# A change to a kernel

A Trainium2 kernel in raw Bass. Each change is traced through the code before it is run; then its result is given, and at the end why.

## The inputs

From the reference program:

~~~python
D_MODEL = 1024
BATCH = 1
SEQ = 256
DEPTH = 2
N_META = 16
N_EVEN = (DEPTH + 1) // 2
N_ODD = DEPTH // 2
EPS = 1e-5
D_SSD = D_MODEL // 2
SSD_HEADDIM = 64
SSD_HEADS = D_SSD // SSD_HEADDIM
SSD_GROUPS = 2
SSD_STATE = 128
SSD_CONV = 5
SSD_CHUNK = 128
SSD_CONV_DIM = D_SSD + 2 * SSD_GROUPS * SSD_STATE
D_DIFF = D_MODEL // 2
DIFF_HEADDIM = 64
DIFF_HEADS = D_DIFF // (2 * DIFF_HEADDIM)
ROPE_THETA = 500000.0
ROPE_DIM = DIFF_HEADDIM // 4
Q_BLOCK = 128
IN_AB = D_SSD + SSD_CONV_DIM + 2 * SSD_HEADS + 3 * D_DIFF
D_HYENA = D_MODEL
HYENA_SHORT = 3
HYENA_BANDS = 16
HYENA_EMB = 2 * HYENA_BANDS + 1
HYENA_FILTER_WIDTH = 64
HYENA_SHIFT = 0.05
HYENA_TARGET = 1e-2
HYENA_FAST_DECAY = 0.3
HYENA_SLOW_DECAY = 1.5
D_FF = 2816
N_EXPERTS = 8
TOP_K = 2
D_FF_EXPERT = 3584
kernel_name = 'hybrid_ssd_diffattn_hyena_moe_encoder'
F32 = jnp.float32
~~~

The reference program's inputs, by name, type and shape:

~~~text
x: float32 [1, 256, 1024]
meta_tokens: float32 [16, 1024]
norm_mix_even: float32 [1, 1024]
w_in_ab: float32 [1, 1024, 3088]
ssd_conv_w: float32 [1, 5, 1024]
ssd_conv_b: float32 [1, 1024]
ssd_a_log: float32 [1, 2, 8]
ssd_dt_bias: float32 [1, 2, 8]
ssd_d: float32 [1, 2, 8]
ssd_norm_w: float32 [1, 512]
diff_lambda: float32 [1, 4, 64]
diff_subln_w: float32 [1, 128]
w_out_ab: float32 [1, 1024, 1024]
norm_ffn_even: float32 [1, 1024]
ffn_w_gate: float32 [1, 1024, 2816]
ffn_w_up: float32 [1, 1024, 2816]
ffn_w_down: float32 [1, 2816, 1024]
norm_mix_odd: float32 [1, 1024]
hy_w_in: float32 [1, 1024, 3072]
hy_b_in: float32 [1, 3072]
hy_conv_w: float32 [1, 3, 3072]
hy_conv_b: float32 [1, 3072]
hy_f_w1: float32 [1, 33, 64]
hy_f_b1: float32 [1, 64]
hy_f_w2: float32 [1, 64, 64]
hy_f_b2: float32 [1, 64]
hy_f_w3: float32 [1, 64, 64]
hy_f_b3: float32 [1, 64]
hy_f_w4: float32 [1, 64, 2048]
hy_f_freq: float32 [1, 3, 64]
hy_skip: float32 [1, 1024]
hy_w_out: float32 [1, 1024, 1024]
hy_b_out: float32 [1, 1024]
norm_ffn_odd: float32 [1, 1024]
moe_router: float32 [1, 1024, 8]
moe_w_gate: float32 [1, 8, 1024, 3584]
moe_w_up: float32 [1, 8, 1024, 3584]
moe_w_down: float32 [1, 8, 3584, 1024]
final_norm: float32 [1024]
~~~

## The kernel

This version passes the check below. Parts that the changes do not touch are left out, as marked.

~~~python
from contextlib import ExitStack
import math
import numpy as np
import concourse.bass as bass
from concourse import mybir
F32 = mybir.dt.float32
F32R = mybir.dt.float32r
BF16 = mybir.dt.bfloat16
I32 = mybir.dt.int32
ALU = mybir.AluOpType
ACT = mybir.ActivationFunctionType
AX = mybir.AxisListType
P = 128
D = 1024
KT = D // P
SEQ = 256
META = 16
# ... lines 18 to 28 left out
NE = 8
# ... lines 30 to 32 left out
SLOT = 11 * 256
GROUP = 32
GROUPS = 3
CAP = GROUP * GROUPS
WIDE = 512
SIDE = WIDE // 4
MAIN = WIDE - SIDE
# ... lines 40 to 46 stand in the diff
LAMBDA_INIT = 0.8 - 0.6 * math.exp(-0.3 * 0)
TWO_PI_A = 6.28125
TWO_PI_B = 2.0 * math.pi - TWO_PI_A
ROUND = 12582912.0
C_NME, C_CW, C_CB, C_SNW, C_SUB, C_NFE, C_NMO, C_BIN, C_SKIP, C_BOUT, C_A = 0, 8, 48, 56, 60, 61, 69, 77, 101, 109, 117
C_HCW, C_HCB, C_NFO, C_FIN, C_B = 128, 200, 224, 232, 240
C_FV = 256
K_SIZES = [("ident", P), ("perm", P), ("cos", T), ("sin", T), ("uf", 3 * T), ("ub", 3 * T), ("cf", 2 * HALF), ("sf", 2 * HALF),
           ("ck", HALF), ("sk", HALF), ("ci", 2 * SEQ), ("si", 2 * SEQ), ("wc", KT * 2 * META), ("us", 2 * SEQ), ("iota", CAP), ("tri", NE * NE),
           ("nth", LATER * NE), ("expert", LATER * NE)]
K_AT = {}
# ... lines 58 to 63 left out
def shape_constants():
    f32 = np.float32
    c = np.zeros((P, K_ALL), f32)
    def put(name, a):
        at, n = K_AT[name]
# ... lines 69 to 77 left out
    pos = np.arange(T, dtype=f32)
# ... lines 79 to 122 left out
class Steps:
    def __init__(self, eng, chain):
        self.eng, self.chain, self.count, self.i, self.per = eng, chain, {}, None, {}
    def __call__(self, ins, sem=None):
        sem = self.chain if sem is None else sem
        ins.then_inc(sem, 1)
        n = self.count[id(sem)] = self.count.get(id(sem), 0) + 1
        self.eng.wait_ge(sem, n if self.i is None or id(sem) not in self.per else self.per[id(sem)] * self.i + n)
# ... lines 131 to 133 left out
        self.i, self.per = i, {id(s): k for s, k in per}
        self.start = dict(self.count)
    def end(self, times):
# ... lines 137 to 142 left out
    def add(group, first, n=1):
# ... lines 144 to 220 left out
ORDER = tile_order()
NUMBER = {key: n for n, key in enumerate(ORDER)}
CREDIT = {"gate": 4, "up": 4}
def trunk(nc, A, out):
    ctx = ExitStack()
    with ctx:
        sems = {}
        def sem(name):
            if name not in sems:
                sems[name] = ctx.enter_context(nc.semaphore(name))
            return sems[name]
# ... lines 232 to 238 left out
        ps = [ctx.enter_context(nc.psum_tensor(f"ps{i}", [P, 512], F32)) for i in range(8)]
        bank = [ps[(len(ORDER) + b) % 8] for b in range(8)]
# ... lines 241 to 275 left out
        unit = [raw[:, r, :] for r in range(12)] + [raw_ring[:, r, SLOT - 2048:SLOT] for r in range(2)]
        xg = sb("xg", [P, BATCH, KT, CAP])
        SEL = sb("SEL", [P, 2, BATCH, CAP], F32R)
        rt = sb("rt", [P, 640])
        SELT = sb("SELT", [P, SEQ], F32R)
        gcur = sb("gcur", [P, 2])
        gslot = sb("gslot", [P, 1])
        esg = sb("esg", [P, MAIN])
        eh = sb("eh", [P, MAIN])
        ehT = sb("ehT", [P, 2, 4, GROUPS, GROUP])
        GATHER = (6, 7, 2, 3)
        ye = ktab[:, K_FIRST + 2 * D:K_FIRST + 3 * D]
        NI = ITEMS + 1
        place, gatev = rt[:, 384:384 + 2 * NI], rt[:, 416:416 + 2 * NI]
        xw = [ktab[:, K_FIRST + 3 * D + SEQ * k:K_FIRST + 3 * D + SEQ * (k + 1)] for k in range(KT)]
        assert K_FIRST + 3 * D + SEQ * KT <= K_AT["us"][0]
        rs = rt[:, 632:634]
        osb2 = xn[:].rearrange("p k t -> p (k t)")[:, 0:2 * D].rearrange("p (t d) -> p t d", t=2)
        final_w, final_sq = (ktab[:, K_FIRST + (3 + i) * D:K_FIRST + (4 + i) * D] for i in range(2))
        def const(name, *dims):
            at, n = K_AT[name]
            a = ktab[:, at:at + n]
# ... lines 298 to 301 left out
        CK, SK, CI, SI, US, WC = const("ck", 2), const("sk", 2), const("ci", 2), const("si", 2), const("us", 2), const("wc", KT)
# ... lines 303 to 305 left out
        def area(at, a, b=None, c=None):
            n = a * (b or 1) * (c or 1)
            assert at + n <= arena_n, (at, n)
# ... lines 309 to 341 left out
        KE = KR = area(0, 2, D)
        KO = KI = area(2048, 2, D)
# ... lines 344 to 363 left out
        ytmp = area(22032, 2, SEQ)
        def ready(eng, group, k):
            n = NUMBER[(group, k)]
            eng.wait_ge(sem("tile_ready"), n + 1)
# ... lines 368 to 381 stand in the diff
            return PER_ITEM * i + (p + 1 - len(ABSENT))
        def unit_in(p):
            return sem(f"unit_in{p % UNITS}")
        def arrivals(i, p):
            return 16 * (PER_ITEM // UNITS) * i + 16 * (p // UNITS + 1 - (p % UNITS in ABSENT))
# ... lines 387 to 426 left out
        moe = {n: A[n] for n in ("moe_w_gate", "moe_w_up", "moe_w_down")}
        @block.sync
        def _(sp):
            for tt in range(2):
                sp.dma_start(xtok[:, tt, :], A["x"][0, tt * P:(tt + 1) * P, :]).then_inc(sem(f"x{tt}_in"), 16)
            sp.dma_start(prow[C_NME:C_NME + KT, 0, :], A["norm_mix_even"].rearrange("e (t p) -> (e t) p", p=P)).then_inc(sem("nme_in"), 16)
            for n, (src, k) in enumerate(stream[0:2]):
                sp.dma_start(slot(n, k), src).then_inc(slot_in[n % RING], 16)
            rows = [(0, C_CW, A["ssd_conv_w"].rearrange("e k (t p) -> (e k t) p", p=P)),
# ... lines 436 to 451 left out
            for which, at, src in rows:
                sp.dma_start(prow[at:at + src.shape[0], which, :], src).then_inc(sem("param_in"), 16)
            for k, name in enumerate(("hy_f_b1", "hy_f_b2", "hy_f_b3")):
                sp.dma_start(prow[k:k + 1, 2, 0:64], A[name]).then_inc(sem("param_in"), 16)
            sp.dma_start(prow[3:6, 2, 0:64], A["hy_f_freq"][0]).then_inc(sem("param_in"), 16)
            assert len(rows) + 4 == 24
            for n, (src, k) in enumerate(stream):
                if n < 2:
                    continue
                if n >= RING:
                    sp.wait_ge(sem("tile_ready"), NUMBER[last_tile(n - RING)] + 1)
                if n == B_DN + 4:
                    sp.dma_start(ktab[:, K_FIRST:K_FIRST + 2 * D].rearrange("p (a b) -> p a b", a=2), A["k_window"][:, 0:2, :]).then_inc(sem("filter_in"), 16)
                    sp.dma_start(win[2], A["k_window"][:, 2, :]).then_inc(sem("filter_in"), 16)
                    sp.wait_ge(sem("xn2_ready"), KT)
                    sp.dma_start(fw4[0:64, :], A["hy_f_w4"][0]).then_inc(sem("filter_in"), 16)
                sp.dma_start(slot(n, k), src).then_inc(slot_in[n % RING], 16)
            sp.wait_ge(sem("hyena_done"), 1)
            def free(i, p):
                if isinstance(i, int) and i == 0:
                    if p < UNITS or p - UNITS in ABSENT:
                        return
# ... lines 474 to 521 stand in the diff
            with sp.If(more > 0):
                with sp.Fori(0, more) as j:
                    e = sp.value_load(tab[0:1, bass.ds(j + 2, 1)], min_val=0, max_val=NE - 1)
                    later(j + NE, e)
            for tt in range(2):
                for half, name in enumerate(("out_ready_dve", "out_ready_act")):
                    sp.wait_ge(sem(name), tt + 1)
                    c = slice(512 * half, 512 * half + 512)
                    sp.dma_start(out[0, tt * P:(tt + 1) * P, c], osb2[:, tt, c]).then_inc(sem("out_done"), 16)
            sp.wait_ge(sem("out_done"), 64)
# ... lines 532 to 581 left out
        def _(act):
# ... lines 583 to 635 left out
            def ssd_silu(j):
                act.wait_ge(sem("conv_ready"), j + 1)
                a(nc.scalar.activation(xbc[:, j, :], convt[:, j % 2, :], ACT.Silu), sem("xbc_ready"))
# ... lines 639 to 689 left out
            for step in range(4):
                for h in (2 * step, 2 * step + 1):
                    if step >= 2:
                        act.wait_ge(sem("tile_ready"), NUMBER[("y", step - 2)] + 1)
# ... lines 694 to 741 left out
            def ring_high(n, i=0, k=KT):
                act.wait_ge(slot_in[n % RING], 16 * (n // RING + 1) + 16 * i)
                nc.scalar.activation(high_of(n, k), ring[:, n % RING, 0:256 * k], ACT.Copy).then_inc(sem("ring_high"), 1)
# ... lines 745 to 756 left out
            def gate(i, b):
                act.wait_ge(used("gate"), 4 * i + b + 1 + CREDIT["gate"])
                a(nc.scalar.activation(sg[:, b, :], sg[:, b, :], ACT.Silu), sem("silu_ready"))
            def gate_and_up(i, c, k):
# ... lines 761 to 763 left out
                act.wait_ge(sem("tile_ready"), 8 * i + base + 4 * c + 4)
# ... lines 765 to 773 left out
            act.wait_ge(sem("tile_ready"), NUMBER[("up", FFT - 1)] + 1)
            ring_high(B_DN + 1, 0, 11)
            for d in range(8):
                if d % 2 == 0:
                    act.wait_ge(sem("half_done"), d // 2 + 1)
                else:
                    act.wait_ge(sem("tile_ready"), NUMBER[("down", d)] + 1)
# ... lines 781 to 798 left out
            def spectrum(k):
                part, half = k // 2, k % 2
                dst = KR if part < 2 else KI
                copy("kspec", k, dst[:, part % 2, 512 * half:512 * half + 512], P, slice(0, 512))
            for m in range(12):
                if m + 2 < 12:
                    act.wait_ge(sem("tile_ready"), NUMBER[("hy", 2 * m + 1)] + 1)
# ... lines 806 to 819 left out
                if m >= 10:
                    half = m - 10
                    for tt in range(3):
                        copy("vx", 3 * half + tt, vtok[tt][:, 512 * half:512 * half + 512], P, slice(0, 512))
            sqrt_table()
            for k in range(KT):
                squares("ho", "squares4", k, slice(META, T))
            t = ready(act, "ss4", 0)
            a(nc.scalar.activation(rs, t[:, 0:2], ACT.Sqrt, bias=eps[:, 0:1], scale=1.0 / D), sem("row_root"))
            act.wait_ge(sem("row_rstd"), 1)
            for half, group in enumerate(("xk", "xm")):
                for tt in range(2):
                    a(nc.scalar.activation(xtk_hi[:, tt, 512 * half:512 * half + 512], ready(act, group, tt)[:, :], ACT.Identity, scale=rs[:, tt:tt + 1]),
# ... lines 833 to 844 stand in the diff
                    nc.scalar.activation(xg[:, 0:width, d, :], bank[GATHER[d % 4]][:, 0:width * CAP].rearrange("p (e c) -> p e c", e=width),
                                         ACT.Copy).then_inc(sem("xg_even"), 1)
            def result(i, p):
                act.wait_ge(sem("unit_used"), consumed(i, p))
                for half in range(2):
                    nc.scalar.activation(ye[0:64, 512 * half:512 * half + MAIN], bank[4 + half][0:64, 0:MAIN], ACT.Copy).then_inc(sem("ye_main"), 1)
                act.wait_ge(sem("selt_ready"), 2 * i)
                for half in range(2):
                    c = slice(512 * half, 512 * half + 512)
                    act.wait_ge(sem("ye_main"), 2 * i + (half - 1))
                    act.wait_ge(sem("ye_side"), 8 * i + (4 * half - 4))
# ... lines 856 to 868 stand in the diff
            item(0, True)
            with act.Fori(1, BATCH) as i:
                item(i)
# ... lines 872 to 885 stand in the diff
                with act.Fori(0, more) as j:
                    later(j + NE, j)
            sqrt_table()
            for half in range(2):
                for tt in range(2):
# ... lines 891 to 893 left out
                    nc.scalar.activation(final_sq[:, 0:512], bank[2 * half + tt][:, :], ACT.Square,
# ... lines 895 to 900 left out
            for tt in range(2):
                c = slice(512, 1024)
                nc.scalar.activation(osb2[:, tt, c], osb2[:, tt, c], ACT.Identity, scale=rstd[:, tt:tt + 1]).then_inc(sem("out_ready_act"), 1)
        @block.vector
        def _(dve):
# ... lines 906 to 1027 left out
            def combine(item, k, dst, exps):
# ... lines 1029 to 1034 left out
                mult_add(dst, pk[:, 1, :], stat[:, k1, 3:4], pk[:, 0, :], sem("a_ready"))
# ... lines 1036 to 1085 left out
            def weighted_low(k, col, s="xn2_ready", first=0):
                dve.wait_ge(sem("xn_high"), first + k + 1)
# ... lines 1088 to 1098 left out
            V.memset(crd[:, 2:3], 0.0).then_inc(used("gate"), CREDIT["gate"])
# ... lines 1100 to 1103 left out
            def scaled_gate(i, b):
                n = base_gate + 4 * (b // 2) + b % 2
                dve.wait_ge(sem("tile_ready"), 8 * i + n + 1)
                v(V.tensor_tensor(sg[:, b, :], ps[n % 8][:, 0:T], rstd[:], ALU.mult), used("gate"))
            base = NUMBER[("up", 0)]
            def up(i, b):
                n = base + 4 * (b // 2) + b % 2
                dve.wait_ge(sem("silu_ready"), 4 * i + b + 1)
                dve.wait_ge(sem("tile_ready"), 8 * i + n + 1)
# ... lines 1113 to 1125 left out
            with dve.Fori(0, 5) as i:
                v.loop(i, [(used("gate"), 4), (used("up"), 4), (sem("dve_chain"), 4), (sem("ffh_ready"), 4)])
# ... lines 1128 to 1141 left out
                        v(V.tensor_tensor(hT[:, j, :], hT[:, j, :], ffp[:, j % 2, :], ALU.add), used("down"))
# ... lines 1143 to 1175 left out
            for m in range(12):
# ... lines 1177 to 1199 left out
                if m == 8:
                    v(V.tensor_tensor(hyc[:, 8:16, :], hyc[:, 8:16, :], hyc[:, 0:8, :], ALU.mult), sem("v_ready"))
                    for dst, op in ((v_plus, ALU.add), (v_minus, ALU.subtract)):
                        v(V.tensor_copy(dst, hyc[:, 8:16, META:META + P]))
                        v(V.tensor_tensor(dst[:, :, 1:META + 1], hyc[:, 8:16, META + 1:2 * META + 1], hyc[:, 8:16, META - 1::-1], op), sem("v_ready"))
# ... lines 1205 to 1219 left out
            for j in range(8):
# ... lines 1221 to 1226 left out
                v(V.tensor_tensor(xn[:, j, 0:SEQ], ytmp[:, 1, :], hyc[:, 16 + j, META:T], ALU.mult), sem("yh_ready"))
# ... lines 1228 to 1252 left out
            v(V.reciprocal(rs, rs), sem("row_rstd"))
# ... lines 1254 to 1257 left out
            def select_batch(b):
                for tt in range(2):
                    mine = place[:, NI * tt + BATCH * b:NI * tt + BATCH * b + BATCH].rearrange("p (e a) -> p e a", a=1).to_broadcast([P, BATCH, CAP])
                    each = iota.rearrange("p (a c) -> p a c", a=1).to_broadcast([P, BATCH, CAP])
                    V.tensor_tensor(SEL[:, tt, :, :], each, mine, ALU.is_equal).then_inc(sem("sel_ready"), 1)
            def select(i):
                for tt in range(2):
                    V.tensor_scalar(SEL[:, tt, 0, :], iota, column(place, tt, i), None, ALU.is_equal).then_inc(sem("sel_ready"), 1)
# ... lines 1266 to 1280 left out
            v(V.tensor_scalar(flag, t[:, 16:24], float(CAP) + 0.5, None, ALU.is_gt))
            v(V.tensor_scalar(over, t[:, 16:24], 2.0 * CAP + 0.5, None, ALU.is_gt), used("pos"))
# ... lines 1283 to 1290 left out
                v(V.reciprocal(m1[:, 4:6], m1[:, 2:4]))
                v(V.tensor_tensor(gate3[:, :, 0:NE], by_tok(ex), over_e(m1[:, 4:6]), ALU.mult))
            nth_at = rt[:, 456:464]
            hit, turn_no, prod3 = (rt[:, 464 + LATER * NE * q:464 + LATER * NE * (q + 1)] for q in range(3))
# ... lines 1295 to 1311 stand in the diff
                    for g in range(4):
                        src = eh[GROUP * g:GROUP * g + GROUP, :].rearrange("p (b c) -> p b c", b=GROUPS)[:, :, GROUP * q:GROUP * q + GROUP]
                        V.transpose(ehT[GROUP * q:GROUP * q + GROUP, s % 2, g, :, :], src).then_inc(sem("ehT_ready"), 1)
            def gathered(before, width):
                for d in range(1, KT, 2):
                    dve.wait_ge(sem("gather_ready"), before + d + 1)
                    V.tensor_copy(xg[:, 0:width, d, :], bank[GATHER[d % 4]][:, 0:width * CAP].rearrange("p (e c) -> p e c", e=width)).then_inc(sem("xg_odd"), 1)
            def result(i, p):
                dve.wait_ge(sem("unit_used"), consumed(i, p))
                for half in range(2):
                    for g in range(2):
                        V.tensor_copy(ye[GROUP * g:GROUP * g + GROUP, 512 * half + MAIN:512 * half + WIDE],
                                      bank[4 + half][GROUP * g + 64:GROUP * g + 96, 0:SIDE]).then_inc(sem("ye_side"), 1)
                    V.tensor_copy(ye[64:CAP, 512 * half:512 * half + 256], bank[4 + half][64:CAP, SIDE:MAIN]).then_inc(sem("ye_side"), 1)
                    V.tensor_copy(ye[64:CAP, 512 * half + 256:512 * half + WIDE], bank[4 + half][CAP:P, SIDE:MAIN]).then_inc(sem("ye_side"), 1)
                dve.wait_ge(sem("ye_side"), 8 * i)
                for half in range(2):
                    c = slice(512 * half, 512 * half + 512)
                    dve.wait_ge(sem("ye_high"), 2 * i + (half - 1))
                    V.scalar_tensor_tensor(out=ye_lo[0:CAP, c], in0=ye[0:CAP, c], scalar=gslot[0:CAP, 0:1], in1=ye_hi[0:CAP, c].bitcast(F32),
                                           op0=ALU.mult, op1=ALU.subtract).then_inc(sem("ye_split"), 1)
# ... lines 1333 to 1339 stand in the diff
                v(V.tensor_tensor(nth_at, nth_at, flag, ALU.subtract))
                v(V.tensor_tensor(turn3, nth, over_k(nth_at), ALU.subtract))
                v(V.tensor_tensor(hit3, turn3, over_k(flag), ALU.is_lt))
                v(V.tensor_scalar(prod3, turn3, -0.5, None, ALU.is_gt))
# ... lines 1344 to 1348 left out
                v(V.tensor_scalar(turn3, turn3, -float(CAP), -float(CAP), ALU.mult, ALU.add))
                for tt in range(2):
                    v(V.tensor_tensor(prod3, turn3, over_k(place[:, NI * tt:NI * tt + NE]), ALU.add))
                    v(V.tensor_tensor(prod3, prod3, hit3, ALU.mult))
                    v(V.tensor_reduce(place3[:, tt, NE:ITEMS], prod3, AX.X, ALU.add))
                    v(V.tensor_tensor(prod3, hit3, over_k(gatev[:, NI * tt:NI * tt + NE]), ALU.mult))
# ... lines 1355 to 1362 stand in the diff
                            select_batch(1)
                        else:
# ... lines 1365 to 1372 stand in the diff
                    turn_hidden(i, s, first)
            gathered(0, BATCH)
            gates()
            later_table()
            item(0, True)
            with dve.Fori(1, BATCH - 1) as i:
                item(i)
            item(BATCH - 1, then="batch", between=lambda: gathered(KT, BATCH))
# ... lines 1381 to 1387 stand in the diff
                gathered(KT * j + 2 * KT, 1)
                for s in range(STAGES):
                    if s == 5:
# ... lines 1391 to 1399 stand in the diff
                    later(j + NE, j)
            dve.wait_ge(sem("final_w_in"), 16)
            for half in range(2):
                c = slice(512 * half, 512 * half + 512)
                for tt in (1, 0):
# ... lines 1405 to 1407 left out
                    V.tensor_tensor(osb2[:, tt, c], bank[2 * half + tt][:, :], final_w[:, c], ALU.mult).then_inc(sem("final_xn"), 1)
# ... lines 1409 to 1417 left out
        def _(pe):
# ... lines 1419 to 1427 left out
            def close(ins):
                ins.then_inc(sem("tile_ready"), 1)
            def mm(o, l, r, start=True, stop=True):
                return nc.tensor.matmul(o, l, r, start=start, stop=stop)
# ... lines 1432 to 1440 left out
            def turn(o, src, n=P):
                return nc.tensor.transpose(o, src, ident[0:n, 0:n])
# ... lines 1443 to 1568 left out
                    o = open_tile("at", 3 * h + kt)
# ... lines 1570 to 1573 left out
            def values(h):
                o = open_tile("o", h)
                pe.wait_ge(used("at"), 3 * h + 3)
# ... lines 1577 to 1655 left out
            def swiglu_columns(i, c, first=False):
                for part in range(2):
                    n = B_FF + 2 * c + part
                    pe.wait_ge(sem("ring_split"), 2 * c + part + 1 + 4 * i)
                    w_hi_, w_lo_ = split_block(n)
                    for j in range(2):
                        if first:
                            g, before = ORDER[base + 4 * c + 2 * part + j - 8]
                            pe.wait_ge(used(g), before + 1)
                        else:
                            pe.wait_ge(used(("gate", "up")[part]), 4 * i + 2 * c + j + 1)
# ... lines 1667 to 1688 left out
                        o2 = [open_tile("down", 2 * b + j) for j in range(2)]
# ... lines 1690 to 1709 left out
            def late_lags():
                o = open_tile("late", 0)
                for c in range(2 * KT):
                    at = 2 * META * (c % KT) + META * (c // KT)
# ... lines 1714 to 1716 left out
            def filter_spectrum(k):
                part = k // 2
                pe.wait_ge(sem("ke_ready" if part < 2 else "ko_ready"), part % 2 + 1)
                table, src = (CK, KE) if part < 2 else (SK, KO)
# ... lines 1721 to 1747 left out
            last.then_inc(sem("tile_ready"), 5)
# ... lines 1749 to 1767 left out
            for k in range(8):
# ... lines 1769 to 1771 left out
                for tt in range(2):
                    rows = vtok[2] if tt else vtok[k % 2]
# ... lines 1774 to 1805 left out
            for b in range(3):
                linear("ho", 2 * b, B_HO + b, xn, SEQ, coming=sem("yh_ready") if b == 0 else None)
# ... lines 1808 to 1825 left out
            o = open_tile("pos", 0)
# ... lines 1827 to 1834 left out
            last.then_inc(sem("tile_ready"), 3)
            def columns(o, rows, w, start, stop):
                for g in range(2):
                    mm(o[GROUP * g:GROUP * g + GROUP, 0:MAIN], rows[g], w[:, 0:MAIN], start, stop)
                for g in range(2):
                    mm(o[GROUP * g + 64:GROUP * g + 96, 0:SIDE], rows[g], w[:, MAIN:WIDE], start, False)
# ... lines 1841 to 1861 stand in the diff
                    p = at + j
                    pe.wait_ge(unit_in(p), arrivals(i, p))
                    w = unit[p % UNITS].rearrange("p (k n) -> p k n", k=2)
                    for k in range(2):
                        b = 2 * j + k
                        tiles = ((0, b) if b < 3 else (2, 0), (1, b) if b < 3 else (3, 0), (2 + b // 2, 1 + b % 2))
                        rows = [ehT[:, s % 2, g, c, :] for g, c in tiles]
# ... lines 1869 to 1882 stand in the diff
            def gather(before, width, first=False, j=None):
                for d in range(KT):
                    if first and d < 4:
                        pe.wait_ge(*((used("xk"), 2), (used("pos"), 1), (sem("row_rstd"), 1), (used("xm"), 2))[d])
                    if d >= 4:
                        copied = (before // 2 if isinstance(before, int) else KT // 2 * j + KT) + d // 2 - 1
                        pe.wait_ge(sem("xg_odd" if d % 2 else "xg_even"), copied)
                    o = bank[GATHER[d % 4]][:, 0:CAP * width]
                    for tt in range(2):
                        mm(o, xtk_hi[:, tt, P * d:P * d + P], SEL[:, tt, 0:width, :].rearrange("p e c -> p (e c)"), tt == 0, False)
                        last = mm(o, xtk_lo[:, tt, P * d:P * d + P], SEL[:, tt, 0:width, :].rearrange("p e c -> p (e c)"), False, tt == 1)
                    last.then_inc(sem("gather_ready"), 1)
            def turn_table(i):
                e = i % BATCH if isinstance(i, int) else 0
                if isinstance(i, int):
                    pe.wait_ge(sem("later_table"), 1)
                else:
                    pe.wait_ge(sem("sel_ready"), 4 * i - 24)
# ... lines 1901 to 1910 stand in the diff
                if i % BATCH == 0:
                    b = i // BATCH
                    pe.wait_ge(sem("sel_ready"), 2 * b + 2)
# ... lines 1914 to 1945 stand in the diff
            item(0, True)
            for i in range(1, NE):
                item(i)
            def turn_residual(i):
                pe.wait_ge(sem("comb_used"), 4 * i - 4)
                pe.wait_ge(sem("selt_ready"), 2 * i)
                pe.wait_ge(sem("h_ready"), STAGES * i)
                for half in range(2):
                    for tt in range(2):
# ... lines 1955 to 1980 stand in the diff
                for half in range(2):
                    for tt in range(2):
                        mm(bank[2 * half + tt][:, :], zero16[:, 0:P], zero16[:, :], False, True)
                with pe.Fori(0, more) as j:
                    later(j + NE, j)
                turn_residual(more + NE)
            i = more + NE
            pe.wait_ge(sem("selt_ready"), 2 * i)
            for half in range(2):
                for part, (rows, made) in enumerate(((ye_hi, "ye_high"), (ye_lo, "ye_split"))):
                    pe.wait_ge(sem(made), 2 * i + (half - 1))
                    for tt in range(2):
                        last = mm(bank[2 * half + tt][:, :], SELT[0:CAP, P * tt:P * tt + P], rows[0:CAP, 512 * half:512 * half + 512], False, part == 1)
                        if part:
# ... lines 1995 to 2015 left out
~~~

## The check

Each version is built for the chip and then run in the instruction-level simulator with its race detector on. The run must end, and the outputs must be finite and agree with the reference within bounds. A version can fail by a data race, a semaphore race, a deadlock, NaN or inf, wrong values, a read of memory that it has not written, or a refusal by the build. The simulator fills memory that was never written with NaN and refuses most reads of bytes that still belong to an earlier tile.

## Change 1, to the kernel above

~~~diff
--- before.py
+++ after.py
@@ -40,7 +40,10 @@
 STAGES = FEXP // WIDE
 UNITS = 14
 PER_ITEM = 6 * STAGES
-ABSENT = (0, 1, 6, 7)
+ABSENT = (8, 9)
+WAVES = ((0, 1), (2, 3), (4, 5), (6,))
+WAVE_AT = (0, 10, 22, 34)
+DOWN_AT = (18, 20, 30, 32, 38, 40)
 BATCH = 4
 LATER = 2 * SEQ // (CAP + 1)
 ITEMS = NE + LATER
@@ -368,14 +371,12 @@
             return ps[n % 8]
         def used(group):
             return sem("used_" + group)
-        def gate_up_at(s, j):
-            return 2 + 6 * s + j
-        def down_at(s, j):
-            return 6 + 6 * s + j
-        def later_gate_up_at(s, j):
-            return 4 + j if s == 0 else 2 + 6 * s + j
-        def later_down_at(s, j):
-            return 2 + 6 * s + (4 if s < STAGES else 0) + j
+        def gate_up_at(wave, q, later=False):
+            return WAVE_AT[wave] + q + (2 if later and wave == 0 else 0)
+        def last_gate(s, later=False):
+            return gate_up_at(s // 2, 2 * len(WAVES[s // 2]) - 1, later)
+        def last_up(s, later=False):
+            return gate_up_at(s // 2, 4 * len(WAVES[s // 2]) - 1, later)
         def consumed(i, p):
             if isinstance(i, int) and i == 0:
                 return p + 1 - sum(q < p for q in ABSENT)
@@ -474,48 +475,47 @@
                     sp.wait_ge(sem("unit_used"), consumed(0, p - UNITS))
                 else:
                     sp.wait_ge(sem("unit_used"), PER_ITEM * i + (p - UNITS + 1 - len(ABSENT)))
-            def load_gu(i, s, j, e, p):
+            def load_gu(i, wave, q, e, p):
                 free(i, p)
-                src = moe[("moe_w_gate", "moe_w_up")[j // 2]][0, bass.ds(e, 1), WIDE * (j % 2):WIDE * (j % 2) + WIDE, WIDE * s:WIDE * s + WIDE]
-                dst = unit[p % UNITS].rearrange("p (k n) -> p k n", k=4)
+                n = len(WAVES[wave])
+                name, part = ("moe_w_gate", "moe_w_up")[q // (2 * n)], q % (2 * n)
+                rows, c = D // (2 * n), WIDE * WAVES[wave][0]
+                src = moe[name][0, bass.ds(e, 1), rows * part:rows * part + rows, c:c + WIDE * n]
+                dst = unit[p % UNITS].rearrange("p (k n) -> p k n", n=WIDE * n)
                 sp.dma_start(dst, src.rearrange("e (k p) n -> p (e k) n", p=P)).then_inc(unit_in(p), 16)
             def load_d(i, p, s, j, e):
                 free(i, p)
                 src = moe["moe_w_down"][0, bass.ds(e, 1), WIDE * s + 256 * j:WIDE * s + 256 * j + 256, :]
                 dst = unit[p % UNITS].rearrange("p (k n) -> p k n", k=2)
                 sp.dma_start(dst, src.rearrange("e (k p) n -> p (e k) n", p=P)).then_inc(unit_in(p), 16)
+            def load_down(i, p, s, e):
+                for j in range(2):
+                    load_d(i, p + j, s, j, e)
             def item(i, e, before=None):
                 first = before is None
-                if not first:
-                    for j in range(2):
-                        load_d(i, j, STAGES - 2, j, before)
-                for s in range(STAGES):
-                    for j in range(4):
-                        load_gu(i, s, j, e, gate_up_at(s, j))
-                    if s == 0 and not first:
-                        for j in range(2):
-                            load_d(i, down_at(0, j), STAGES - 1, j, before)
-                    if first and s == 1:
-                        for n in (1, 3):
-                            sp.wait_ge(sem("tile_ready"), NUMBER[("ho", n)] + 1)
-                    if 0 < s < STAGES - 1:
-                        for j in range(2):
-                            load_d(i, down_at(s, j), s - 1, j, e)
+                for wave, stages in enumerate(WAVES):
+                    for q in range(4 * len(stages)):
+                        if first and gate_up_at(wave, q) == UNITS - 2:
+                            for n in (1, 3):
+                                sp.wait_ge(sem("tile_ready"), NUMBER[("ho", n)] + 1)
+                        load_gu(i, wave, q, e, gate_up_at(wave, q))
+                    if wave:
+                        for s in WAVES[wave - 1]:
+                            load_down(i, DOWN_AT[s], s, e)
+                    elif not first:
+                        load_down(i, ABSENT[0], STAGES - 1, before)
             def later(i, e):
-                for s in range(STAGES):
-                    for j in range(4):
-                        load_gu(i, s, j, e, later_gate_up_at(s, j))
-                    if s:
-                        for j in range(2):
-                            load_d(i, later_down_at(s, j), s - 1, j, e)
-                for j in range(2):
-                    load_d(i, later_down_at(STAGES, j), STAGES - 1, j, e)
+                for wave, stages in enumerate(WAVES):
+                    for q in range(4 * len(stages)):
+                        load_gu(i, wave, q, e, gate_up_at(wave, q, True))
+                    if wave:
+                        for s in WAVES[wave - 1]:
+                            load_down(i, DOWN_AT[s], s, e)
+                load_down(i, PER_ITEM, STAGES - 1, e)
             item(0, 0)
             with sp.Fori(1, NE) as i:
                 item(i, i, i - 1)
-            for s in range(2):
-                for j in range(2):
-                    load_d(NE, 2 * s + j, STAGES - 2 + s, j, NE - 1)
+            load_down(NE, 0, STAGES - 1, NE - 1)
             sp.dma_start(final_w, A["final_norm"].partition_broadcast(P)).then_inc(sem("final_w_in"), 16)
             sp.wait_ge(sem("later_table"), 1)
             more = sp.value_load(tab[0:1, 0:1], min_val=0, max_val=LATER)
@@ -833,12 +833,12 @@
                       sem("xtk_high"))
             act.wait_ge(sem("logit_shift"), 1)
             a(nc.scalar.activation(rt[:, 32:48], rt[:, 16:32], ACT.Exp), sem("gate_exp"))
-            def silu(i, s, at=gate_up_at):
+            def silu(i, s, later=False):
                 S = STAGES * i + s
-                act.wait_ge(sem("unit_used"), consumed(i, at(s, 1)))
+                act.wait_ge(sem("unit_used"), consumed(i, last_gate(s, later)))
                 if s or not isinstance(i, int) or i:
                     act.wait_ge(sem("h_ready"), S)
-                nc.scalar.activation(esg[:], bank[0][:, 0:MAIN], ACT.Silu).then_inc(sem("sg_ready"), 1)
+                nc.scalar.activation(esg[:], bank[2 * (s % 2)][:, 0:MAIN], ACT.Silu).then_inc(sem("sg_ready"), 1)
             def gathered(before, width):
                 for d in range(0, KT, 2):
                     act.wait_ge(sem("gather_ready"), before + d + 1)
@@ -856,13 +856,13 @@
                     nc.scalar.activation(ye_hi[0:CAP, c], ye[0:CAP, c], ACT.Identity, scale=gslot[0:CAP, 0:1]).then_inc(sem("ye_high"), 1)
             def scatter_table(i):
                 act.wait_ge(sem("sel_turned"), i + 1)
-                nc.scalar.activation(SELT[0:CAP, :], bank[3][0:CAP, 0:SEQ], ACT.Copy).then_inc(sem("selt_ready"), 1)
-                nc.scalar.activation(gslot[0:CAP, :], bank[3][0:CAP, SEQ:SEQ + 1], ACT.Copy).then_inc(sem("selt_ready"), 1)
+                nc.scalar.activation(SELT[0:CAP, :], bank[6][0:CAP, 0:SEQ], ACT.Copy).then_inc(sem("selt_ready"), 1)
+                nc.scalar.activation(gslot[0:CAP, :], bank[6][0:CAP, SEQ:SEQ + 1], ACT.Copy).then_inc(sem("selt_ready"), 1)
             def item(i, first=False):
                 for s in range(STAGES):
-                    if s == 1 and not first:
-                        result(i, down_at(0, 1))
-                    if s == 4:
+                    if s == 2 and not first:
+                        result(i, ABSENT[1])
+                    if s == 5:
                         scatter_table(i)
                     silu(i, s)
             gathered(0, BATCH)
@@ -872,14 +872,14 @@
             gathered(KT, BATCH)
             with act.Fori(BATCH, NE) as i:
                 item(i)
-            result(NE, 3)
+            result(NE, 1)
             def later(i, j):
                 gathered(KT * j + 2 * KT, 1)
                 for s in range(STAGES):
-                    if s == 4:
+                    if s == 5:
                         scatter_table(i)
-                    silu(i, s, later_gate_up_at)
-                result(i + 1, 3)
+                    silu(i, s, True)
+                result(i + 1, 1)
             act.wait_ge(sem("later_table"), 1)
             more = act.value_load(tab[0:1, 0:1], min_val=0, max_val=LATER)
             with act.If(more > 0):
@@ -1295,17 +1295,17 @@
             hit3, turn3, prod3 = (a.rearrange("p (k e) -> p k e", k=LATER) for a in (hit, turn_no, prod3))
             def over_k(a):
                 return a.rearrange("p (k e) -> p k e", k=1).to_broadcast([P, LATER, NE])
-            def hidden(i, s, at=gate_up_at):
+            def hidden(i, s, later=False):
                 S = STAGES * i + s
                 dve.wait_ge(sem("sg_ready"), S + 1)
-                dve.wait_ge(sem("unit_used"), consumed(i, at(s, 3)))
+                dve.wait_ge(sem("unit_used"), consumed(i, last_up(s, later)))
                 if s or not isinstance(i, int) or i:
                     dve.wait_ge(sem("ehT_ready"), 16 * S)
-                V.tensor_tensor(eh[:], esg[:], bank[1][:, 0:MAIN], ALU.mult).then_inc(sem("h_ready"), 1)
-            def turn_hidden(i, s, first=False, last_at=(down_at(0, 1), 1), at=down_at):
+                V.tensor_tensor(eh[:], esg[:], bank[1 + 2 * (s % 2)][:, 0:MAIN], ALU.mult).then_inc(sem("h_ready"), 1)
+            def turn_hidden(i, s, first=False, last_at=(ABSENT[1], -1)):
                 dve.wait_ge(sem("h_ready"), STAGES * i + s + 1)
                 if s >= 2:
-                    dve.wait_ge(sem("unit_used"), consumed(i, at(s - 1, 1)))
+                    dve.wait_ge(sem("unit_used"), consumed(i, DOWN_AT[s - 2] + 1))
                 elif not first:
                     dve.wait_ge(sem("unit_used"), consumed(i, last_at[s]))
                 for q in range(4):
@@ -1333,7 +1333,7 @@
             def add_result(i, c):
                 dve.wait_ge(sem("comb_ready"), 4 * i - 4 + c + 1)
                 V.tensor_tensor(hT[:, 2 * c:2 * c + 2, META:T], hT[:, 2 * c:2 * c + 2, META:T],
-                                bank[GATHER[c]][:, :].rearrange("p (a b) -> p a b", a=2), ALU.add).then_inc(sem("comb_used"), 1)
+                                bank[6 + c % 2][:, :].rearrange("p (a b) -> p a b", a=2), ALU.add).then_inc(sem("comb_used"), 1)
             def later_table():
                 v(V.tensor_reduce(tabf[0:1, 0:1], flag[0:1, :], AX.X, ALU.add))
                 v(V.tensor_tensor_scan(nth_at, flag, flag, 0.0, ALU.add, ALU.bypass))
@@ -1355,8 +1355,9 @@
                     v(V.tensor_reduce(gate3[:, tt, NE:ITEMS], prod3, AX.X, ALU.add))
             def item(i, first=False, then=None, between=None):
                 for s in range(STAGES):
-                    if s == 1 and not first:
-                        result(i, down_at(0, 1))
+                    if s == 2 and not first:
+                        for c in range(2):
+                            add_result(i, c)
                     if s == 5 and then is not None:
                         dve.wait_ge(sem("sel_turned"), i + 1)
                         if then == "batch":
@@ -1365,8 +1366,10 @@
                             select(i + 1)
                             select_gates(i + 1)
                     hidden(i, s)
+                    if s == 0 and not first:
+                        result(i, ABSENT[1])
                     if s == 2 and not first:
-                        for c in range(4):
+                        for c in (2, 3):
                             add_result(i, c)
                     if s == STAGES - 1 and between is not None:
                         between()
@@ -1381,7 +1384,7 @@
             with dve.Fori(BATCH, NE - 1) as i:
                 item(i)
             item(NE - 1, then="later")
-            result(NE, 3)
+            result(NE, 1)
             def later(i, j):
                 for c in range(4):
                     add_result(i, c)
@@ -1391,9 +1394,9 @@
                         dve.wait_ge(sem("sel_turned"), i + 1)
                         select(i + 1)
                         select_gates(i + 1)
-                    hidden(i, s, later_gate_up_at)
-                    turn_hidden(i, s, last_at=(3, 3), at=later_down_at)
-                result(i + 1, 3)
+                    hidden(i, s, True)
+                    turn_hidden(i, s, last_at=(1, 1))
+                result(i + 1, 1)
             more = dve.value_load(tab[0:1, 0:1], min_val=0, max_val=LATER)
             with dve.If(more > 0):
                 with dve.Fori(0, more) as j:
@@ -1841,21 +1844,27 @@
                 for g in range(2):
                     last = mm(o[GROUP * g + 64:GROUP * g + 96, SIDE:MAIN], rows[2], w[:, 256 * g:256 * g + 256], False, stop)
                 return last
-            def gate_up(i, s, j, at=gate_up_at):
+            def gate_up(i, wave, part, later=False):
                 e = i % BATCH if isinstance(i, int) else 0
-                p = at(s, j)
-                if s or not isinstance(i, int) or i:
-                    if j == 0:
-                        pe.wait_ge(sem("sg_ready"), STAGES * i + s)
-                    if j == 2:
-                        pe.wait_ge(sem("h_ready"), STAGES * i + s)
-                pe.wait_ge(unit_in(p), arrivals(i, p))
-                w = unit[p % UNITS].rearrange("p (k n) -> p k n", k=4)
-                for k in range(4):
-                    kk = 4 * (j % 2) + k
-                    rows = [xg[:, e, kk, GROUP * g:GROUP * g + GROUP] for g in range(GROUPS)]
-                    last = columns(bank[j // 2], rows, w[:, k, :], kk == 0, kk == KT - 1)
-                last.then_inc(sem("unit_used"), 1)
+                stages = WAVES[wave]
+                n = len(stages)
+                if wave or not isinstance(i, int) or i:
+                    pe.wait_ge(sem("h_ready" if part else "sg_ready"), STAGES * i + stages[0])
+                for q in range(2 * n * part, 2 * n * part + 2 * n):
+                    if wave == 0 and not part and q % 2 == 0 and not later:
+                        copied = 4 * (i // BATCH + 1) - (2 if q == 0 else 0)
+                        pe.wait_ge(sem("xg_even"), copied)
+                        pe.wait_ge(sem("xg_odd"), copied)
+                    p = gate_up_at(wave, q, later)
+                    pe.wait_ge(unit_in(p), arrivals(i, p))
+                    w = unit[p % UNITS].rearrange("p (k n) -> p k n", n=WIDE * n)
+                    per = KT // (2 * n)
+                    for k in range(per):
+                        kk = per * (q % (2 * n)) + k
+                        rows = [xg[:, e, kk, GROUP * g:GROUP * g + GROUP] for g in range(GROUPS)]
+                        for half in range(n):
+                            last = columns(bank[part + 2 * half], rows, w[:, k, WIDE * half:WIDE * half + WIDE], kk == 0, kk == KT - 1)
+                    last.then_inc(sem("unit_used"), 1)
             def down(i, at, S, s, begin=False, end=False):
                 pe.wait_ge(sem("ehT_ready"), 16 * (S + s) + 16)
                 for j in range(2):
@@ -1869,14 +1878,15 @@
                         for half in range(2):
                             last = columns(bank[4 + half], rows, w[:, k, 512 * half:512 * half + 512], begin and b == 0, end and b == 3)
                     last.then_inc(sem("unit_used"), 1)
-            def add_result(i):
-                pe.wait_ge(sem("ye_split"), 2 * i)
-                pe.wait_ge(sem("selt_ready"), 2 * i)
-                if not isinstance(i, int) or i > 1:
-                    pe.wait_ge(sem("comb_used"), 4 * i - 4)
-                for c in range(4):
+            def add_result(i, parts):
+                if parts[0] == 0:
+                    pe.wait_ge(sem("ye_split"), 2 * i)
+                    pe.wait_ge(sem("selt_ready"), 2 * i)
+                for c in parts:
+                    if not isinstance(i, int) or i > 1 or c >= 2:
+                        pe.wait_ge(sem("comb_used"), 4 * i - 4 + max(c - 1, 0))
                     for d in range(2):
-                        o, cols = bank[GATHER[c]][:, SEQ * d:SEQ * d + SEQ], slice(P * (2 * c + d), P * (2 * c + d) + P)
+                        o, cols = bank[6 + c % 2][:, SEQ * d:SEQ * d + SEQ], slice(P * (2 * c + d), P * (2 * c + d) + P)
                         mm(o, ye_hi[0:CAP, cols], SELT[0:CAP, :], True, False)
                         last = mm(o, ye_lo[0:CAP, cols], SELT[0:CAP, :], False, True)
                     last.then_inc(sem("comb_ready"), 1)
@@ -1901,10 +1911,10 @@
                 if not isinstance(i, int) or i:
                     pe.wait_ge(sem("comb_used"), 4 * i)
                 for tt in range(2):
-                    turn(bank[3][0:CAP, P * tt:P * tt + P], SEL[:, tt, e, :].bitcast(F32))
+                    turn(bank[6][0:CAP, P * tt:P * tt + P], SEL[:, tt, e, :].bitcast(F32))
                 for tt in range(2):
                     gate = gatev[:, NI * tt + i:NI * tt + i + 1] if isinstance(i, int) else gcur[:, tt:tt + 1]
-                    last = mm(bank[3][0:CAP, SEQ:SEQ + 1], SEL[:, tt, e, :].bitcast(F32), gate, tt == 0, tt == 1)
+                    last = mm(bank[6][0:CAP, SEQ:SEQ + 1], SEL[:, tt, e, :].bitcast(F32), gate, tt == 0, tt == 1)
                 last.then_inc(sem("sel_turned"), 1)
             def item(i, first=False):
                 S = STAGES * i
@@ -1914,32 +1924,24 @@
                     if b:
                         pe.wait_ge(sem("comb_used"), 4 * i - 4)
                         pe.wait_ge(sem("selt_ready"), 2 * i)
+                        pe.wait_ge(sem("h_ready"), S - 1)
                     gather(KT * b, BATCH, first)
-                if not first:
-                    down(i, 0, S - STAGES, STAGES - 2)
-                copied = 4 * (i // BATCH + 1)
-                for s in range(STAGES):
-                    if s == 0:
-                        pe.wait_ge(sem("xg_even"), copied - 2)
-                        pe.wait_ge(sem("xg_odd"), copied - 2)
-                    gate_up(i, s, 0)
-                    if s == 0:
-                        pe.wait_ge(sem("xg_even"), copied)
-                        pe.wait_ge(sem("xg_odd"), copied)
-                    gate_up(i, s, 1)
-                    if s == 2 and not first:
-                        add_result(i)
-                    gate_up(i, s, 2)
-                    gate_up(i, s, 3)
-                    if s == 3:
+                for wave in range(len(WAVES)):
+                    gate_up(i, wave, 0)
+                    if wave == 1 and not first:
+                        add_result(i, (0, 1))
+                    if wave == 2:
                         turn_table(i)
-                    if s == 0 and not first:
-                        down(i, down_at(0, 0), S - STAGES, STAGES - 1, end=True)
-                    elif 0 < s < STAGES - 1:
-                        if s == 1 and not first:
-                            pe.wait_ge(sem("ye_main"), 2 * i)
-                            pe.wait_ge(sem("ye_side"), 8 * i)
-                        down(i, down_at(s, 0), S, s - 1, begin=s == 1)
+                    gate_up(i, wave, 1)
+                    if wave == 0 and not first:
+                        down(i, ABSENT[0], S - STAGES, STAGES - 1, end=True)
+                    if wave == 1 and not first:
+                        add_result(i, (2, 3))
+                        pe.wait_ge(sem("ye_main"), 2 * i)
+                        pe.wait_ge(sem("ye_side"), 8 * i)
+                    if wave:
+                        for s in WAVES[wave - 1]:
+                            down(i, DOWN_AT[s], S, s, begin=s == 0)
             pe.wait_ge(used("logit"), 1)
             occupy(bank[1], 12)
             pe.wait_ge(used("xk"), 2)
@@ -1955,26 +1957,27 @@
                         for k in range(4):
                             mm(bank[2 * half + tt][:, P * k:P * k + P], hT[:, 4 * half + k, META + P * tt:META + P * tt + P], ident, k == 0, False)
             def later(i, j):
-                add_result(i)
+                add_result(i, (0, 1, 2, 3))
                 pe.wait_ge(sem("sel_ready"), 4 * i - 24)
                 pe.wait_ge(sem("comb_used"), 4 * i)
+                pe.wait_ge(sem("h_ready"), STAGES * i)
                 gather(None, 1, j=j)
                 pe.wait_ge(sem("xg_even"), 4 * j + 12)
                 pe.wait_ge(sem("xg_odd"), 4 * j + 12)
-                for s in range(STAGES):
-                    for j4 in range(4):
-                        gate_up(i, s, j4, later_gate_up_at)
-                    if s == 1:
+                for wave in range(len(WAVES)):
+                    gate_up(i, wave, 0, True)
+                    if wave == 2:
+                        turn_table(i)
+                    gate_up(i, wave, 1, True)
+                    if wave == 1:
                         pe.wait_ge(sem("ye_main"), 2 * i)
                         pe.wait_ge(sem("ye_side"), 8 * i)
-                    if s == 3:
-                        turn_table(i)
-                    if s:
-                        down(i, later_down_at(s, 0), STAGES * i, s - 1, begin=s == 1)
-                down(i, later_down_at(STAGES, 0), STAGES * i, STAGES - 1, end=True)
-            down(NE, 0, STAGES * (NE - 1), STAGES - 2)
+                    if wave:
+                        for s in WAVES[wave - 1]:
+                            down(i, DOWN_AT[s], STAGES * i, s, begin=s == 0)
+                down(i, PER_ITEM, STAGES * i, STAGES - 1, end=True)
             turn_residual(NE)
-            down(NE, 2, STAGES * (NE - 1), STAGES - 1, end=True)
+            down(NE, 0, STAGES * (NE - 1), STAGES - 1, end=True)
             pe.wait_ge(sem("later_table"), 1)
             more = pe.value_load(tab[0:1, 0:1], min_val=0, max_val=LATER)
             with pe.If(more > 0):
~~~

### Trace

1. Hunks in order.
 - Constants: ABSENT becomes (8,9); WAVES, WAVE_AT and DOWN_AT are new.
 - Position helpers: `gate_up_at(wave, q)`, `last_gate`, `last_up`.
 - SP: `load_gu` takes 1024-wide or 512-wide pieces into the 14 units; `item`/`later` reorder the loads.
 - ACT: `silu` reads bank 0 or 2; `scatter_table` reads bank 6; `result` moves to s==2.
 - DVE: `hidden` reads bank 1 or 3; `turn_hidden` has new unit_used waits; `add_result` reads banks 6 and 7 and is split in two.
 - PE: `gate_up` fills banks `part + 2 * half`; `add_result` uses banks 6 and 7; `turn_table` uses bank 6; a new `h_ready` wait stands before the gathers; `item`/`later` are reordered.

2. Positions. FEXP is 3584 by the inputs, so STAGES=7 and PER_ITEM=42. Wave 0 takes 0..7, the previous item's last down 8,9, wave 1 10..17, downs 18..21, wave 2 22..29, downs 30..33, wave 3 34..37, downs 38..41. All 42 are covered once. SP's order and PE's order agree: gate/up of a wave, then the previous wave's downs.

3. Do the unit counts survive the new ABSENT? Unit 8 is used in item 0 at p=22 and p=36. `arrivals(0,22)` = 16*(1+1-1) = 16 and `arrivals(0,36)` = 32. Item 1, p=8: 48 + 16*(0+1-1) = 48, the third arrival. `consumed(0,7)` = 8 and `consumed(0,10)` = 9. For item 1, p=0, the reuse wait is 42+(0-14+1-2) = 27, which is the consumption of position 28 (29-2). p=22 in item 0 returns without waiting since 8 is in ABSENT and the unit is fresh. The counts agree.

4. Load shapes. For n=2, `rows` = 1024//4 = 256 and the width is 1024: two k blocks of 1024 floats fill 2048. For n=1, 512 rows by 512 give four blocks of 512. PE reads `n=WIDE * n` with `per` = 2 or 4, so kk runs 0..7 in both. Units 12 and 13 are first filled at p=12 and 13, behind the "ho" waits at `gate_up_at(wave, q) == UNITS - 2` (wave 1, q=2). Whether units 0, 1, 6 and 7 are free before those waits depends on left-out allocation lines; the SP queue has waited `hyena_done` by then.

5. Banks of gate/up against silu and hidden. Stage s=0 gives banks 0 and 1, s=1 gives 2 and 3, s=6 gives 0 and 1; `bank[2 * (s % 2)]` and `bank[1 + 2 * (s % 2)]` match. Wave 1 part 0 waits `sg_ready` at 7i+2, so stages 0 and 1 have left banks 0 and 2; part 1 waits `h_ready` at 7i+2 likewise. For item 1 wave 0, `sg_ready` >= 7 covers item 0's stage 6, and stage 5 before it. These close.

6. Now the gathers, which also use banks 2 and 3: `GATHER = (6, 7, 2, 3)`. With d=0..7 the banks are 6,7,2,3,6,7,2,3. ACT copies the even d (banks 6,2,6,2) and DVE the odd d (7,3,7,3). Is each bank copied out before the next PE write into it? Inside `gather`, d=6 waits xg_even >= 0+3-1 = 2, meaning d=0 and d=2 are copied, so bank 2 is free for d=6. d=7 waits xg_odd >= 2. Those close within the gather.

7. What follows the gather on PE in item 0? The printed hunk goes straight from `gather(KT * b, BATCH, first)` to `gate_up(i, wave, 0)` for wave 0. There, i=0, so the sg_ready/h_ready wait is skipped. At q=0, `copied = 4 * (i // BATCH + 1) - (2 if q == 0 else 0)` = 2. PE waits xg_even >= 2 and xg_odd >= 2, both already met by the d=6 and d=7 waits. Next it waits the weight unit at p=0, a DMA that says nothing about ACT. Then it runs kk=0 and kk=1 with `half in range(n)`, n=2, into `bank[0]` and `bank[2]`.

8. Who holds bank 2 at that moment? d=6 wrote it and PE then went on with d=7. ACT must still run its third copy (d=4, bank 6) and its fourth, `xg[:, 0:width, 6, :]` from `bank[GATHER[2]]` = bank 2. That fourth copy is what raises xg_even to 4. PE waits for xg_even >= 4 only at q=2, after positions 0 and 1 have written kk=0..3 into bank 2. Thus the matmul write to bank 2 and ACT's read of d=6 are ordered by nothing.

9. Could another wait close it? ACT's copy waits only `gather_ready` >= 7, which orders it after the gather matmul, not before the gate matmul. The bank list is `ps[(len(ORDER) + b) % 8]`, a permutation, so bank 2 is a single physical bank. The two touch the same quadrants: the gather output spans all 128 partitions, and `columns` writes all of them. The old code put wave-start gates into bank 0 only, so its wait of copied-2 protected the xg data for the first four kk and no bank; with bank 2 added, the same number no longer suffices. The Trainium skill's PSUM page says an engine pair on the same bank and quadrant must be semaphore-guarded and that the hardware does not arbitrate.

10. Item 4 repeats it: copied = 8-2 = 6, while d=6 of the second gather is the eighth even copy. The sg_ready >= 28 wait does not help, since ACT raises it in item 3's last `silu`, before `gathered(KT, BATCH)`. Up bank 3 closes: part 1 comes after q=2's wait for the full xg_odd. In `later`, PE waits 4*j+12, the full count, before `gate_up`, so that path closes too.

11. Remaining bank 6/7 uses. `turn_table` waits comb_used >= 4i, all four combines copied, before writing bank 6. `add_result` for c=2 waits 4i-4+1, so bank 6 part c=0 has been read; c=3 waits for c=1. The gather at item 4 waits `h_ready` >= S-1 = 27, covering stage 5's banks 2 and 3. These close.

12. Deadlock check: DVE at s==2 consumes c=0,1 before hidden(2), and then c=2,3. PE issues parts (0,1) before wave 1's up and (2,3) before the downs, each needing only earlier DVE and ACT events. No cycle appears.

13. Ranking: the unguarded pair on bank 2 in item 0, with no semaphore path between its two accesses, is met on the first item whatever the schedule. It would also spoil values, but the race detector is expected to report the access first.

Verdict before the run: it fails with a data race (chance of passing: 4 in 100).

### Result

The version failed with a data race.

~~~text
PsumBankConflict: PSUM bank conflict (core 0): Activation READ(ps6) and the earlier PE WRITE(ps6) both use PSUM bank 6, partitions 0-31, and nothing orders them: the earlier instruction is PE instruction #2980 and engine Activation is only synchronized with PE instructions through #2969.
Prior Instruction I-8125 :  PE Matmult out=[dt.float32@ps6_set:[[512, 32], [1, 384]]] in=[dt.float32@raw_set+512:[[24576, 128], [1, 384]], dt.float32@xg_set:[[3072, 128], [1, 32]]] start_tensor_calc=True stop_tensor_calc=False tile_size=(128, 32) tile_position=(0, 0) 
Current Instruction I-2033 : ACT Activation wait:S[gather_ready]>=7 out=[dt.float32@xg_set+576:[[3072, 128], [768, 4], [1, 96]]] in=[dt.float32@ps6_set:[[512, 128], [1, 384]], 0, 1, 0] func=ActivationFunctionType.Copy  update:S[xg_even]++1
~~~

## Trying a fix

Step 8 found this: `ps6` is `bank[2]`, ACT's `gather_ready`>=7 copy is d=6, and PE #2980 is the first `half` 1 matmul, eleven after #2969. A repair can hold PE until that copy's `xg_even` increment; bank 3 is already guarded at q=2.

~~~diff
--- before.py
+++ after.py
@@ -1853,7 +1853,7 @@
                 for q in range(2 * n * part, 2 * n * part + 2 * n):
                     if wave == 0 and not part and q % 2 == 0 and not later:
-                        copied = 4 * (i // BATCH + 1) - (2 if q == 0 else 0)
+                        copied = 4 * (i // BATCH + 1)
                         pe.wait_ge(sem("xg_even"), copied)
-                        pe.wait_ge(sem("xg_odd"), copied)
+                        pe.wait_ge(sem("xg_odd"), copied - (2 if q == 0 else 0))
                     p = gate_up_at(wave, q, later)
                     pe.wait_ge(unit_in(p), arrivals(i, p))
~~~

At q=0 PE now waits for `xg_even` 4 in item 0 and 8 in item 4, so ACT has read bank 2 after both gathers. Those copies need only `gather_ready`, already issued, so no cycle appears. Bank 3 is first written in part 1, after the full `xg_odd`. `later` already waits for both full counts. The remaining risk is a fault hidden behind this early stop, in the new unit schedule or left-out lines. Chance of passing: 85 in 100.

The patched version passed the check.

The run confirms that the full `xg_even` count at q=0 orders bank 2, and the check found no second fault; the patched version was not run on a chip. It cures the fault with the exact count that the last reader of bank 2 raises. It gives up the overlap of the first two gate pieces with ACT's third and fourth copies. The same line mends item 4, whose race no run reached alone.

## Why change 1 failed

The deciding rule, in the checker's message and in the Trainium skill's PSUM page, is that two engines on one bank and quadrant need ordering. Before the change the early gates wrote `bank[j // 2]`, bank 0, which the gathers do not use, so the short count had only xg data to guard. That page says the hardware does not arbitrate and colliding reads mostly return wrong data, so a chip is exposed too (not run).

The trace in hindsight. The forecast was right, and for the real cause. Steps 7 and 8 decided it, and both hold. Recounted: `copied` at q=0 was 2 at item 0 and 6 at item 4, where `xg_even` had to reach 4 and 8. Step 4 left the early occupants of the units to left-out lines; the passing run reports no conflict there. Step 13's expectation that the race is reported before any spoiled value is settled; the spoiled values themselves are not run. The message also settles step 9's search for another ordering path: it names no ordering beyond PE #2969. The item 4 repeat in step 10 was not reached by the failing run; the patched version has it closed, since `xg_even` >= 8 at q=0 covers the d=6 copy of the second gather.

To carry over. When a change lets a stage write a further PSUM bank, find the last access to that bank by another engine, read or write, and check that some wait orders the new write after it; a count chosen to protect SBUF data may stop short of it.
